# A change to a kernel

A Trainium2 kernel in raw Bass. Each change is traced through the code before it is run; then its result is given, and at the end why.

## The inputs

From the reference program:

~~~python
D_MODEL = 1024
BATCH = 1
SEQ = 1024
DEPTH = 1
CTX_LEN = 256
GRID_W = 64
D_MIX = D_MODEL
D_CONV = D_MIX // 2
D_RWKV = D_MIX - D_CONV
RWKV_HEAD = 64
RWKV_HEADS = D_RWKV // RWKV_HEAD
W_LORA = 64
A_LORA = 64
G_LORA = 128
N_DIR = 2
D_FF = ((8 * D_MODEL // 3 + 127) // 128) * 128
PROJ = 3 * D_CONV + 3 * D_RWKV + W_LORA + A_LORA + G_LORA
RMS_EPS = 1e-6
GN_EPS = 64e-5
DECAY_SCALE = math.exp(-0.5)
HEAD_DIM = 64
FOX_HEADS = 8
SB_HEADS = 4
POOL_GROUPS = 4
POOL_WINDOWS = (2, 4, 8, 16)
POOL_GROUP_DIM = 64
FOX_W = FOX_HEADS * HEAD_DIM
SB_W = SB_HEADS * HEAD_DIM
POOL_W = POOL_GROUPS * POOL_GROUP_DIM
D_MIX_2 = FOX_W + POOL_W + SB_W
Q_BLOCK = 128
EPS = 1e-6
NEG = -1e30
IN_SPLITS = (
    FOX_W, FOX_W, FOX_W, FOX_W,
    FOX_HEADS,
    POOL_W, POOL_W,
    SB_W, SB_W, SB_W, SB_W,
)
D_IN = sum(IN_SPLITS)
_drawn_inputs = setup_inputs
def setup_inputs(seed=0):
    out = dict(first_inputs(seed))
    for name, value in second_inputs(seed + 1).items():
        if name != "x":
            out[name + "_2"] = value
    return out
def setup_inputs(seed=0):
    import zlib
    import numpy as np
    out = dict(_drawn_inputs(seed))
    spreads = {}
    factors = {'ctx': 8.0,
     'c_ctx': 8.0,
     'ada_b': 3.484,
     'rw_w0': 2.736,
     'rw_w_up': 7.157,
     'rw_k_k': 8.0,
     'rw_k_a': 7.414,
     'rw_ln_g': 4.995,
     'rw_ln_b': 8.0,
     'ffn_conv_b': 8.0,
     'norm_g_2': 5.069,
     'q_norm_g_2': 8.0,
     'k_norm_g_2': 8.0,
     'pool_scale_2': 8.0}
    for name, (base, spread) in spreads.items():
        noise = np.random.default_rng([zlib.crc32(name.encode()), seed]).standard_normal(out[name].shape)
        drawn = base * np.exp(spread * noise) if base else spread * noise
        out[name] = __import__('jax').numpy.asarray(drawn.astype(out[name].dtype))
    for name, factor in factors.items():
        out[name] = (out[name] * factor).astype(out[name].dtype)
    return out
~~~

## The kernel

This version passes the check below. Parts that the changes do not touch are left out, as marked.

~~~python
import numpy as np
import concourse.bass as bass
import concourse.mybir as mybir
from contextlib import ExitStack
F32 = mybir.dt.float32
F32R = mybir.dt.float32r
BF16 = mybir.dt.bfloat16
ALU = mybir.AluOpType
ACT = mybir.ActivationFunctionType
P = 128
D = 1024
KD = D // P
SEQ, CTX = 1024, 256
TOK = CTX + SEQ
HEAD = 64
CH = 512
PAIRS = CH // P
NFF = 22
GRID_W = 64
GRID_H = SEQ // GRID_W
C = 64
NCTX, NSEQ = CTX // C, SEQ // C
STEPS = NCTX + NSEQ
SLOTS = STEPS + NCTX
DECAY_SCALE = float(np.exp(-0.5))
RMS_EPS, GN_EPS = 1e-6, 64e-5
BANK = 512
# ... lines 28 to 36 left out
CONS = {}
# ... lines 38 to 42 left out
NCON, NKEPT = _at, CONS["tri"][0]
# ... lines 44 to 65 left out
def product(nc, out, w_hi, w_lo, x_hi, x_lo, nk, cols):
    for k in range(nk):
        for n, (w, x) in enumerate(((w_hi, x_hi), (w_hi, x_lo), (w_lo, x_hi))):
            last = nc.tensor.matmul(out, w[:, k, :], x[:, k, cols], start=(k == 0 and n == 0),
                                    stop=(k == nk - 1 and n == 2))
    return last
def projections(nc, d, t):
# ... lines 73 to 77 left out
    JOBS = [(g, x) for g in range(3) for x in range(2)]
    NJ = len(JOBS)
# ... lines 80 to 93 left out
    TILES = [(("w", 0), None, 0), (("g", 0), None, 1), (("v", 0), None, 2), (("k", 0), ("w", 0), 0), (("r", 0), ("g", 0), 1)]
    slot = {name: s for name, _, s in TILES}
# ... lines 96 to 107 left out
    before = {name: old for name, old, _ in TILES}
# ... lines 109 to 116 left out
    with ExitStack() as st:
        sem = Sems(nc, st, "b_")
        sb = lambda n, s, dt=F32: st.enter_context(nc.sbuf_tensor("b_" + n, s, dt))
        raw = t["raw_in"]
# ... lines 121 to 130 left out
        r, k, v, kk, wa = (tmp[:, i] for i in range(5))
# ... lines 132 to 135 left out
        ops = flat[:, 0:8 * BANK].rearrange("p (s n a c) -> p s n a c", s=2, a=4, c=C)
        th = flat[:, 8 * BANK:12 * BANK].rearrange("p (s a c) -> p s a c", s=2, a=2)
        cum, pinv, kd = (flat[:, (12 + 2 * i) * BANK:(14 + 2 * i) * BANK].rearrange("p (s c) -> p s c", s=2) for i in range(3))
# ... lines 139 to 151 left out
        pre = [[t["h_spare"][:, x, :, P * i:P * (i + 1)] for i in range(2)] for x in range(2)]
        block_bank = (ps[PS_HEADS], ps[PS_NORM])
        quarter = lambda h, b: slice(HEAD * h + HEAD // 2 * b, HEAD * h + HEAD // 2 * (b + 1))
        conv_w, k_k, r_k, k_a = t["v_conv_a_w"], t["v_k_k"], t["v_r_k"], t["v_k_a"]
        cols = lambda g: slice(GROUPS[g][0], GROUPS[g][0] + GROUPS[g][1])
        seq = lambda g: slice(BANK * (g - 1), BANK * g)
        width = lambda g: GROUPS[g][1]
        job = lambda m, j: m * NJ + (j + 1)
        block = st.enter_context(nc.Block())
        @block.sync
        def _(sp):
            def load_w(name):
                i = tile_no[name]
                sp.wait_ge(sem("lo"), i)
                sp.dma_start(raw, d["w1"][i]).then_inc(sem("raw"), 16)
            def store_job(m, j):
                g, x = JOBS[j]
# ... lines 169 to 176 stand in the diff
            def store_vt(m):
                sp.wait_ge(sem("vt"), m * 3 + 3)
                for c in range(2):
                    for h in range(2):
                        rows, heads = slice(C * c, C * c + C), slice(HEAD * h, HEAD * h + HEAD)
                        for s0, n in ((0, STEPS), (STEPS, NCTX)):
                            dst = d["vts"][s0:s0 + n, heads, m, :].rearrange("(j c) s v -> c s j v", c=2)[c]
                            sp.dma_start(dst, vt[rows, 0:n // 2, heads]).then_inc(sem("vt_stored"), 16)
            def store_conv(c):
                sp.wait_ge(sem("read_d"), dve_read[("cb", c, 2)])
                sp.dma_start(d["mixd"][:, c], y).then_inc(sem("conv_stored"), 16)
            def load_lora(m):
                if m:
                    sp.wait_ge(sem("p_lora"), m * NJ)
# ... lines 191 to 213 left out
            sp.dma_start(d["sgs"], sq[:, 0:SEQ]).then_inc(sem("sg_stored"), 16)
# ... lines 215 to 235 left out
                load_w(("v", n + 1) if n + 1 < PAIRS else ("cx", n))
                store_vt(n)
                store_conv(c)
            m = PAIRS - 1
# ... lines 240 to 246 stand in the diff
                    sp.dma_start(pre[x][i], d["ops"][x, :, slot:slot + 2, :, C:3 * C].rearrange("p j q z -> p (j q) z")).then_inc(sem(f"pre{x}{i}"), 16)
            store_job(m, 2)
            store_bonus(m)
            store_job(m, 3)
            store_job(m, 4)
            for i in range(2):
                for x in range(2):
                    sp.wait_ge(sem(f"raw_blocks{x}"), i + 1)
                    for h in range(2):
                        for b in range(2):
# ... lines 257 to 267 stand in the diff
        @block.tensor
        def _(pe):
            def sums(g):
# ... lines 271 to 289 left out
                        mm = nc.tensor.matmul(modps[:, n, :], mod_rows[:, P * n:P * (n + 1)], t["c_ident"][0:2, 0:2], start=True, stop=True)
# ... lines 291 to 342 left out
                                 stop=True).then_inc(sem("p_norms"), 1)
            def scan_blocks(x, i):
                pe.wait_ge(sem(f"pre{x}{i}"), 16)
# ... lines 346 to 359 stand in the diff
            for g in (1, 2):
                dense("w", 0, g)
                dense("g", 0, g)
# ... lines 363 to 424 left out
        def _(act):
# ... lines 426 to 429 left out
                act.wait_ge(sem("raw"), 16 * (i + 1))
# ... lines 431 to 451 left out
                        act.wait_ge(sem("made"), job(m, 2 * g + 1))
# ... lines 453 to 474 left out
                    act.wait_ge(sem("made"), job(m, j - 2))
# ... lines 476 to 481 left out
                act.wait_ge(sem("cum"), job(m, j))
# ... lines 483 to 529 left out
            for x, g in (("w", 0), ("w", 1), ("g", 1), ("w", 2), ("g", 2)):
                src = there(x, 0, g)
# ... lines 532 to 615 left out
        def _(pool):
# ... lines 617 to 625 left out
            def parts(m, j):
                g, x = JOBS[j]
                s, n = j % 2, width(g)
                pool.wait_ge(sem("cum"), job(m, j))
                TT(th[:, s, 0, 0:n], cum[:, s, 0:n], th[:, s, 0, 0:n], ALU.subtract).then_inc(sem("cex"), 1)
                pool.wait_ge(sem("kk"), m * 3 + (g + 1))
# ... lines 632 to 673 left out
        def _(dve):
# ... lines 675 to 691 left out
            def sums(m, j):
# ... lines 693 to 695 left out
                flat = [cum[:, s, 0:n], t["c_reset"][:, x, 0:n], th[:, s, 0, 0:n]]
                out, reset, data = flat if x == 0 else [a[:, ::-1] for a in flat]
                nc.vector.tensor_tensor_scan(out, reset, data, 0.0, ALU.mult, ALU.add).then_inc(sem("cum"), 1)
                TS(kd[:, s, 0:n], th[:, s, 1, 0:n], k_a[:, m:m + 1], ka1[:, m:m + 1], ALU.mult, ALU.add).then_inc(sem("km"), 1)
            def products(m, j):
                g, x = JOBS[j]
                s, (at, n) = j % 2, GROUPS[g]
# ... lines 703 to 720 stand in the diff
                    dve.wait_ge(sem("made"), job(n - 1, 2 * g + 1))
                elif g == 0:
                    dve.wait_ge(sem("sg_stored"), 16)
                TS(kk[:, cols(g)], k[:, cols(g)], k_k[:, n:n + 1], None, ALU.mult).then_inc(sem("kk_raw"), 1)
                dve.wait_ge(sem("kk_raw"), n * 3 + (g + 1))
                TT(sq[:, cols(g)], kk[:, cols(g)], kk[:, cols(g)], ALU.mult).then_inc(sem("sq"), 1)
            def normed(n, g):
# ... lines 728 to 732 left out
                TT(kk[:, cols(g)], kk[:, cols(g)], rn[:, cols(g)], ALU.mult).then_inc(sem("kk"), 1)
# ... lines 734 to 883 left out
def scan(nc, d, t):
    DIRS, HEADS = range(2), range(2)
    ROWS = [slice(HEAD * h, HEAD * h + HEAD) for h in HEADS]
# ... lines 887 to 893 stand in the diff
        ring = lambda n, s, many: [[sb(f"{n}{x}{i}", s) for i in range(many)] for x in DIRS]
        hc = sb("hc", [P, KD // 2, 2, SEQ], F32R)
        op_ring = ring("op", [P, PAIRS, 4 * C], 3)
        op = [[slot[:].rearrange("p q (a c) -> p a q c", a=4) for slot in op_ring[x]] for x in DIRS]
        bk = ring("bk", [P, PAIRS, 2, C], 2)
        y = sb("y", [P, PAIRS, SEQ])
        with ExitStack() as early:
            pre_ring = [[early.enter_context(nc.sbuf_tensor(f"c_pre{x}{i}", [P, 2, PAIRS, 2 * C], F32)) for i in range(2)] for x in DIRS]
# ... lines 902 to 904 left out
        vz = ring("vz", [P, 2, PAIRS, C], 3)
        lm = ring("lm", [P, 2, PAIRS, 2, C], 2)
        ud = ring("ud", [P, BATCH, PAIRS, C], 2)
        td = ring("td", [P, BATCH, PAIRS, C], 2)
        sc = ring("sc", [P, PAIRS, C], 2)
        yd, = zip(*ring("yd", [P, PAIRS, HB], 1))
        gg, = zip(*ring("gg", [P, PAIRS, C], 1))
        s1, = zip(*ring("s1", [P, PAIRS, C], 1))
        pre = [[slot[:].rearrange("p j q (a c) -> p a j q c", a=2) for slot in pre_ring[x]] for x in DIRS]
        raw, = zip(*ring("raw", [P, BATCH, PAIRS, C], 1))
        nb = sb("nb", [P, HB * (HB + 1)])
        ui = sb("ui", [P, HB * (HB + 1)])
        ti = sb("ti", [P, HB, HB])
        mul = sb("mul", [P, 2048])
        wi = sb("wi", [P, HB // 2 * HB // 2])
        bank = [[st.enter_context(nc.psum_tensor(f"c_ps{x}{n}", [P, BANK], F32)) for n in range(4)] for x in DIRS]
        S = lambda name, x: sem(f"{name}{x}")
        half = lambda ap, w=0: ap[:, PAIRS * C * w:PAIRS * C * (w + 1)].rearrange("p (q c) -> p q c", q=PAIRS)
        quad = lambda ap: ap[:].rearrange("p (q w c) -> p q w c", q=PAIRS, w=2)
        first = lambda ap: ap[:, 0:PAIRS * HB].rearrange("p (q c) -> p q c", q=PAIRS)
        z_out = lambda x, h: half(bank[x][2 + h], 1)
        slot_of = lambda x, s: (s, SLOTS - 1 - s)[x]
# ... lines 927 to 933 stand in the diff
        pres = {s: 2 * ((s + 10) // BATCH) + (s + 10) % BATCH for s in range(STEPS)
                if (s + 10) % BATCH < 2 and (s + 10) // BATCH < NBATCH}
        block = st.enter_context(nc.Block())
        @block.sync
        def _(sp):
            def wait(name, x, value):
                if value > 0:
                    sp.wait_ge(S(name, x), value)
            def load(x, u):
                slot = slot_of(x, u)
# ... lines 944 to 950 stand in the diff
                done = sem(f"w1_raw{n}") if n < 3 else t["ahead"](f"w1_{n}")
                sp.dma_start(w1_raw[:, n % 2], d["w_out"][n // 2][:, n % 2, 0:KD // 2]).then_inc(done, 16)
            def load_conv():
                for k in range(KD // 2):
                    sp.dma_start(hc[:, k, 1].bitcast(F32), d["mixd"][:, k]).then_inc(sem(f"hc{k}"), 16)
            def load_pre(i):
                for x in DIRS:
                    wait("p_pre", x, i - 3)
                    slot = min(slot_of(x, 2 * i), slot_of(x, 2 * i + 1))
                    sp.dma_start(pre_ring[x][i % 2][:].rearrange("p j q z -> p (j q) z"),
                                 d["ops"][x, :, slot:slot + 2, :, C:3 * C].rearrange("p j q z -> p (j q) z")).then_inc(S(f"pre{i % 2}_", x), 16)
            def store_raw(T):
                for x in DIRS:
                    wait("raw", x, 2 * T)
# ... lines 965 to 968 left out
            def load_blocks(T):
                if T:
                    sp.wait_ge(sem("pb"), 128 * T)
                    sp.wait_ge(sem("w_last"), T)
                sp.dma_start(nb[:, 0:HB * HB], d["pb"][T].rearrange("x h b n r c -> (x h b n) (r c)")).then_inc(sem("nb"), 16)
            def store_blocks(T):
                sp.wait_ge(sem("ui"), T + 1)
                sp.dma_start(d["ub"][T].rearrange("x h b n r c -> (x h b n) (r c)"), ui[:, 0:HB * HB]).then_inc(sem("ub"), 16)
                sp.wait_ge(sem("ti"), T + 1)
                sp.dma_start(d["tb"][T].rearrange("x h b n r c -> (x h b n) (r c)"), ti[:].rearrange("p r c -> p (r c)")).then_inc(sem("tb"), 16)
            def load_inverse(T):
                def of_diag(x, src):
                    for h in HEADS:
                        for b in range(2):
                            sp.dma_start(ud[x][T % 2][quarter(h, b), :, :, cols32(b)].rearrange("p j q c -> p (j q) c"),
# ... lines 984 to 990 stand in the diff
                sp.wait_ge(sem("ub"), 16 * (T + 1))
                of_level(1, d["ub"])
                of_diag(0, d["ub"])
                sp.wait_ge(sem("tb"), 16 * (T + 1))
                of_level(0, d["tb"])
                of_diag(1, d["tb"])
            def step(s):
                for x in DIRS:
                    if s + 2 < STEPS:
# ... lines 1000 to 1011 left out
                if s == 11:
                    for x in DIRS:
                        wait("p_pre", x, 2 * NBATCH - 2)
# ... lines 1015 to 1019 left out
                if s in pres:
                    if pres[s] % 2:
                        store_raw(pres[s] // 2)
                    if pres[s] + 2 < 2 * NBATCH:
                        load_pre(pres[s] + 2)
            load_blocks(0)
            for x in DIRS:
                load(x, 0)
            load_pre(2)
# ... lines 1029 to 1034 stand in the diff
            load_blocks(1)
            sp.wait_ge(sem("clear"), 1)
            store_blocks(0)
            load_inverse(0)
            load_pre(6)
            load_pre(7)
            for s in range(STEPS):
# ... lines 1042 to 1079 stand in the diff
                wait(f"inv{u // BATCH % 2}_", x, 96 * (u // BATCH // 2 + 1))
                j = place(x, u)
# ... lines 1082 to 1089 stand in the diff
                j = place(x, u)
                for q in range(PAIRS):
                    for h in HEADS:
# ... lines 1093 to 1165 stand in the diff
                if more:
                    both_dirs(last_u, u)
        @block.scalar
        def _(act):
            def wait(name, x, value):
                if value > 0:
                    act.wait_ge(S(name, x), value)
            def copy(out, src, scale=1.0):
                return nc.scalar.activation(out, src, ACT.Copy, scale=scale)
            def blocks(x, i):
                wait("p_pre", x, i - 1)
                if i >= 4:
                    act.wait_ge(sem("pb"), 128 * (i // 2 - 1))
                j = i % 2 * 2
                copy(raw[x][:, j:j + 2].rearrange("p j q c -> p (j q c)"), bank[x][3][:]).then_inc(S("raw", x), 1)
            def token_major(x, u):
                wait("p_bk", x, u + 1)
                copy(bk[x][u % 2][:].rearrange("p q h c -> p (q h c)"), bank[x][0][:]).then_inc(S("bk", x), 1)
            def level_y(x, u):
                wait("p_yd", x, u + 1)
                copy(yd[x][:], first(bank[x][0])).then_inc(S("yd", x), 1)
            def last_u(x, u):
                wait("p_u", x, u + 1)
                for h in HEADS:
                    a = copy(ud[x][u // BATCH % 2][quarter(h, x), place(x, u), :, cols32(1 - x)],
                             first(bank[x][3])[quarter(h, x)], -1.0)
                a.then_inc(S("u", x), 1)
            def chain_g(x, s):
                wait("p_g", x, s + 1)
                copy(gg[x][:], half(bank[x][2])).then_inc(S("gg", x), 1)
# ... lines 1196 to 1202 stand in the diff
                copy(y[:, :, tokens(x, s)], half(bank[x][2], 1)).then_inc(S("yo", x), 1)
            def both_dirs(part, *a):
                for x in DIRS:
                    part(x, *a)
            both_dirs(token_major, 0)
            for i in (2, 3, 4, 5):
                both_dirs(blocks, i)
            both_dirs(level_y, 0)
            both_dirs(last_u, 0)
            for s in range(STEPS):
                u, more = s + 1, s + 1 < STEPS
                if more:
# ... lines 1215 to 1226 left out
        def _(dve):
            TT, TS, STT = nc.vector.tensor_tensor, nc.vector.tensor_scalar, nc.vector.scalar_tensor_tensor
            def wait(name, x, value):
                if value > 0:
                    dve.wait_ge(S(name, x), value)
            def chain_y(x, s):
                wait("p_y", x, s + 1 - NCTX)
                wait("yo", 1 - x, 2 * MET - 1 - s - NCTX + 1)
                part = y[:, :, tokens(x, s)]
                TT(part, part, half(bank[x][2], 1), ALU.add).then_inc(S("yo", x), 1)
# ... lines 1237 to 1239 left out
                tick[0] += 1
                dve.wait_ge(sem("inv_op"), tick[0])
            def triangles(x, u):
                wait("p_lm", x, u + 1)
# ... lines 1244 to 1249 stand in the diff
                TT(sc[x][1 - s % 2][:], s1[x][:], bc(t["pend"][:, x, slot_of(x, s)], 2, C), ALU.mult).then_inc(S("sc", x), 1)
            def tiles(buf, m, row, col):
                n, size = HB // (2 * m), 2 * m * (HB + 1)
                start = row * HB + col
                part = buf[:, 0:n * size].rearrange("p (b z) -> p b z", z=size)
                end = start + m * HB
                if end > size:
                    return buf[:, start:end].rearrange("p (b i c) -> p b i c", b=1, c=HB)[:, :, :, 0:m]
                return part[:, :, start:end].rearrange("p b (i c) -> p b i c", c=HB)[:, :, :, 0:m]
            def dot(out, left, right, negate):
                rows, js, cols = *left.shape[1:], right.shape[2]
# ... lines 1261 to 1263 left out
            def dots(out, left, right, negate):
# ... lines 1265 to 1268 left out
                for j in range(m):
                    last = TT(cube(term(j)), bc(left[:, :, :, j], 3, m), bc(right[:, :, j], 2, m), ALU.mult)
# ... lines 1271 to 1277 left out
            def blocks(T, part):
                m = HB // 2
                w = wi[:].rearrange("p (i k) -> p i k", i=m)
                top, low = slice(0, m // 2), slice(m // 2, m)
                n12, u11, u12, u22 = (tiles(*a)[:, 0] for a in ((nb, m, 0, m), (ui, m, 0, 0), (ui, m, 0, m), (ui, m, m, m)))
                w8 = wi[:, 0:2 * 64].rearrange("p (b i k) -> p b i k", b=2, i=8)
                if part == 0:
                    dve.wait_ge(sem("nb"), 16 * (T + 1))
                    if T:
                        dve.wait_ge(sem("ub"), 16 * T)
                        dve.wait_ge(sem("ti"), T)
                    diag = lambda buf: buf[:, 1:HB * HB:2 * (HB + 1)]
                    done(TS(diag(ui), diag(nb), -1.0, None, ALU.mult))
                    for z in (2, 4):
                        n = HB // (2 * z)
                        flat_w = wi[:, 0:n * z * z]
                        dots(flat_w, tiles(nb, z, 0, z), tiles(ui, z, z, z), True)
                        dots(tiles(ui, z, 0, z), tiles(ui, z, 0, 0), flat_w.rearrange("p (b i k) -> p b i k", b=n, i=z), False)
                    for b in range(2):
                        dot(w8[:, b], tiles(nb, 8, 0, 8)[:, b], tiles(ui, 8, 8, 8)[:, b], False)
                if part == 1:
                    for b in range(2):
                        dot(tiles(ui, 8, 0, 8)[:, b], tiles(ui, 8, 0, 0)[:, b], w8[:, b], True)
                    dot(w[:, :, top], n12[:, :, top], u22[:, top, top], False)
                if part == 2:
                    dot(w[:, :, low], n12, u22[:, :, low], False)
                    dve.sem_inc(sem("w_last"), 1)
                    dot(u12[:, low], u11[:, low, low], w[:, low], True)
                if part == 3:
                    dot(u12[:, top], u11[:, top], w, True)
                    dve.sem_inc(sem("ui"), 1)
# ... lines 1309 to 1323 left out
            for s in range(STEPS):
# ... lines 1325 to 1333 left out
                T, part = (s + 7) // BATCH, (s + 7) % BATCH
# ... lines 1335 to 1337 left out
        def _(pool):
# ... lines 1339 to 1353 left out
def mix_up(nc, d, t):
    G = range(2)
    CONV = KD // 2
    PLAIN = 2
    ROWS = GRID_H // 2
    cols = lambda g: slice(BANK * g, BANK * (g + 1))
    UP_FIRST = [(0, 0), (1, 0), (0, 1), (1, 1)]
    with ExitStack() as st:
        sem = Sems(nc, st, "e_")
        sb = lambda n, s, dt=F32: st.enter_context(nc.sbuf_tensor("e_" + n, s, dt))
# ... lines 1364 to 1373 left out
        raw = sb("raw_up", [P, 2, KD, P])
# ... lines 1375 to 1398 left out
        FIRST = (A11, A12, S1, A22)
        made = lambda slot, i: i + 1 if slot in FIRST else i - PLAIN + 1
# ... lines 1401 to 1426 left out
        def _(sp):
# ... lines 1428 to 1437 left out
            sp.dma_start(sg, d["sgs"]).then_inc(sem("gate_in"), 16)
# ... lines 1439 to 1441 left out
                sp.dma_start(bonus[j], d["mixd"][:, CONV + j]).then_inc(sem(f"bonus_in{j}"), 16)
# ... lines 1443 to 1481 left out
        def _(pe):
# ... lines 1483 to 1613 left out
        def _(act):
# ... lines 1615 to 1654 left out
                act.wait_ge(sem("pre"), KD * g + k + 1)
# ... lines 1656 to 1695 left out
                    act.wait_ge(sem("raw"), 16 * i)
# ... lines 1697 to 1699 left out
                    act.wait_ge(sem("pre"), 2 * KD)
# ... lines 1701 to 1811 left out
                    pool.wait_ge(sem("raw"), 16 * i)
# ... lines 1813 to 1910 left out
                    ).then_inc(sem("pre"), 1)
# ... lines 1912 to 2079 left out
    z_hi, z_lo, z_raw, raw = mem["z_hi"], mem["z_lo"], mem["z_raw"], t["raw_down"]
# ... lines 2081 to 2091 left out
    cols = lambda g: slice(BANK * g, BANK * (g + 1))
# ... lines 2093 to 2103 left out
    grid, acc, act_g, last = t["grid"], t["conv_sum"], mem["gated"], NFF - 1
# ... lines 2105 to 2127 left out
        rows = slice(2 * n, 2 * n + 2)
        sp.dma_start(x[:, rows, cols(g)], d["x1s"][:, rows, cols(g)]).then_inc(sem(f"x_in{g}"), 16)
    def store_x3(sp, g, n):
        rows = slice(2 * n, 2 * n + 2)
# ... lines 2132 to 2324 left out
    TT, STT = nc.vector.tensor_tensor, nc.vector.scalar_tensor_tensor
# ... lines 2326 to 2425 left out
def attention(nc, d, t):
    QT = SEQ // P
    SB, FOX = 2, 4
# ... lines 2429 to 2433 left out
    FF, PX, PG = "ff", ("px0", "px1"), ("pg0", "pg1")
    AHEAD = [(FF, 0), (PX[0], 0), (PG[0], 0), (PX[1], 0), (PG[1], 0)]
    START = [(FF, 0), (PX[0], 0), (FF, 1), (PX[0], 1)]
    TILES = [n for n, _ in AHEAD] + [f"{n}{m}" for m in range(TURNS) for n in "qkvg"]
# ... lines 2438 to 2450 left out
    cols = lambda g: slice(BANK * g, BANK * (g + 1))
    head = lambda h: slice(HEAD * h, HEAD * (h + 1))
    keys = lambda p: P * (p + 1)
    parts = lambda p: [(at, min(keys(p), at + BANK)) for at in range(0, keys(p), BANK)]
# ... lines 2455 to 2461 left out
    with ExitStack() as st:
        sem = Sems(nc, st, "g_")
        sb = lambda n, s, dt=F32: st.enter_context(nc.sbuf_tensor("g_" + n, s, dt))
        x, raw_down = t["x"], t["raw_down"]
        raw = raw_down[:, :, 0:KD]
        w_hi, w_lo = ([t["w_2"][:, :, 2 * P * i + P * a:2 * P * i + P * (a + 1)] for i in range(2)] for a in range(2))
        with nc.sbuf_tensor("g_z_hi", [P, NFF, BANK], F32R) as z_hi:
# ... lines 2469 to 2494 left out
        sc, px = logits, pt[:].rearrange("p x b c -> p x (b c)")
# ... lines 2496 to 2539 left out
                sp.wait_ge(down["sem"](f"w_lo{w}"), down["units"] // 2)
# ... lines 2541 to 2551 left out
            sp.wait_ge(sem("cum"), 1)
# ... lines 2553 to 2593 left out
        def _(pe):
            def bank_free(c):
                if c > 3:
                    pe.wait_ge(sem("read"), c - 3 if c <= NAHEAD else c)
# ... lines 2598 to 2618 left out
                pe.wait_ge(sem("read"), chunk[(f"v{m}", g)] + 1)
# ... lines 2620 to 2636 left out
                    pe.wait_ge(sem("read"), chunk[(f"k{n}", p // 4)] + 1)
# ... lines 2638 to 2649 left out
            def turn_weights(i, h):
# ... lines 2651 to 2655 left out
                src = s2 if n < FOX else sc
# ... lines 2657 to 2683 left out
                    pe.wait_ge(sem("read"), len(CHUNKS))
# ... lines 2685 to 2726 left out
            pe.wait_ge(sem("read"), NAHEAD)
# ... lines 2728 to 2754 left out
        def _(act):
# ... lines 2756 to 2770 left out
            def gate(n, g, dst):
                src = there(n, g)
                A(dst[:, cols(g)], src, ACT.Tanh, scale=0.5)
                A(sq[:, 0, cols(g)], src, ACT.Copy).then_inc(sem("read"), 1)
# ... lines 2775 to 2783 left out
                      ).then_inc(sem("read"), 1)
# ... lines 2785 to 2794 left out
                    A(vt[m % 2][:, 4 * g:4 * g + 4].rearrange("p b c -> p (b c)"), there(f"t{m}", g), ACT.Copy).then_inc(sem("read"), 1)
# ... lines 2796 to 2799 left out
                        act.wait_ge(sem("read"), chunk[(("sq", "sk")[x] + str(m), 1)] + 1)
# ... lines 2801 to 2826 left out
            act.wait_ge(down["sem"]("x3_stored"), 64)
# ... lines 2828 to 2830 left out
            def read_ff(g):
                src = there(FF, g)
# ... lines 2833 to 2835 left out
                A(px[:, j, cols(g)], there(PX[j], g), ACT.Copy).then_inc(sem("read"), 1)
            read_ff(0)
            read_px(0, 0)
            act.wait_ge(down["sem"]("w_lo1"), down["units"] // 2)
# ... lines 2840 to 2845 left out
            act.wait_ge(sem("read"), 3)
# ... lines 2847 to 2887 left out
        def _(pool):
# ... lines 2889 to 2896 left out
            pool.wait_ge(down["sem"]("w_lo0"), down["units"] // 2)
# ... lines 2898 to 2930 left out
        def _(dve):
# ... lines 2932 to 2935 left out
                dve.wait_ge(sem("read"), chunk[(FF, 1)] + 1)
# ... lines 2937 to 2941 left out
                nc.vector.tensor_tensor_scan(v[0:8], ones(SEQ)[0:8], q[1][0:8], 0.0, ALU.mult, ALU.add).then_inc(sem("cum"), 1)
            def pooled(j):
                x, mean, run = px[:, j], rstd[:, 0], s2[:].rearrange("p x s -> p (x s)")
                dve.wait_ge(sem("read"), chunk[(PX[j], 1)] + 1)
                nc.vector.tensor_tensor_scan(run[:, RIM:RIM + SEQ], ones(SEQ), x, 0.0, ALU.mult, ALU.add).then_inc(sem("run"), 1)
                dve.wait_ge(sem("run"), j + 1)
                for h, win in enumerate(W_POOL[j]):
                    rows = head(h)
# ... lines 2950 to 2958 left out
                dve.wait_ge(sem("read"), chunk[(n, g)] + 1)
# ... lines 2960 to 2966 left out
                    dve.wait_ge(down["sem"]("x3_stored"), 128)
                STT(out=out, in0=halves(pb[1 + j][:]), scalar=half_scale[:, j:j + 1], in1=halves(gs[j][:]), op0=ALU.mult,
                    op1=ALU.mult).then_inc(sem("out"), 1)
            def squared(m, p):
                x, g = p // 2, p % 2
                src = (q, k)[x][m % 2]
                dve.wait_ge(sem("read"), chunk[(f"{AT[p][0]}{m}", g)] + 1)
                dve.wait_ge(sem("silu"), 2 + 2 * m)
                TT(sq[:, x, cols(g)], src[:, cols(g)], src[:, cols(g)], ALU.mult).then_inc(sem(f"squared{x}"), 1)
            def normed(m, p):
# ... lines 2977 to 2981 left out
                src = (q, k)[x][m % 2][:, cols(g)]
# ... lines 2983 to 3093 left out
            add_part(PARTS - 2)
            add_part(PARTS - 1)
            for f in range(PARTS):
                add_final(f)
# ... lines 3098 to 3104 stand in the diff
def program(nc):
    d = {n: nc.dram_tensor(n, s, F32, kind="ExternalInput").ap() for n, s in DRAM_IN.items()}
    d.update({n: nc.dram_tensor(n, s, F32, kind="Internal").ap() for n, s in SCRATCH.items()})
    d["out"] = nc.dram_tensor("out", [KD, P, SEQ], F32, kind="ExternalOutput").ap()
    with ExitStack() as whole:
        ahead = Sems(nc, whole, "ahead_")
        keep = lambda st, n, s, dt=F32, **k: st.enter_context(nc.sbuf_tensor(n, s, dt, **k))[:]
# ... lines 3112 to 3121 left out
        with ExitStack() as mixer:
            t["con_mixer"] = keep(mixer, "con_mixer", [P, NCON - NKEPT], side="right")
            tri, reset = (t["con_mixer"][:, CONS[n][0] - NKEPT:sum(CONS[n]) - NKEPT] for n in ("tri", "reset"))
# ... lines 3125 to 3160 left out
def constants():
    row, col = np.arange(P)[:, None], np.arange(P)[None, :]
    s, u = (np.arange(P) % C)[:, None], np.arange(C)[None, :]
    tri = lambda keep: keep.astype(np.float32)
# ... lines 3165 to 3171 stand in the diff
    parts["invcount"] = (1.0 / np.minimum(np.arange(16)[None, None, :] + 1, win)).reshape(P, 32)
    parts["invwin"] = (1.0 / win).reshape(P, 2)
    return np.concatenate([parts[n].astype(np.float32) for n in CONS], 1)
def kernel(**a):
    import concourse.bacc as bacc
    from concourse.bass_utils import run_bass_kernel_spmd
    a = {n: np.asarray(x) for n, x in a.items()}
# ... lines 3179 to 3188 left out
    vec = {"norm1_g": column(a["norm1_g"][0]), "norm2_g": column(a["norm2_g"][0]), "final_g": column(a["final_g"]),
# ... lines 3190 to 3194 left out
           "qg": np.tile(a["q_norm_g_2"][0], 2)[:, None], "kg": np.tile(a["k_norm_g_2"][0], 2)[:, None],
# ... lines 3196 to 3201 left out
    FF = 28
# ... lines 3203 to 3224 left out
~~~

## The check

Each version is built for the chip and then run in the instruction-level simulator with its race detector on. The run must end, and the outputs must be finite and agree with the reference within bounds. A version can fail by a data race, a semaphore race, a deadlock, NaN or inf, wrong values, a read of memory that it has not written, or a refusal by the build. The simulator fills memory that was never written with NaN and refuses most reads of bytes that still belong to an earlier tile.

## Change 1, to the kernel above

~~~diff
--- before.py
+++ after.py
@@ -169,8 +169,9 @@
                 at, n = GROUPS[g]
                 s0 = at // C if g or x == 0 else STEPS
                 sp.wait_ge(sem("made"), job(m, j))
-                sp.dma_start(d["ops"][x, :, s0:s0 + n // C, m],
-                             ops[:, j % 2, 0:n // C].rearrange("p s a c -> p s (a c)")).then_inc(sem(f"ops_stored{j % 2}"), 16)
+                for to, rows in (((slice(0, P), slice(0, P)),) if x == 0 else ((slice(0, HEAD), slice(HEAD, P)), (slice(HEAD, P), slice(0, HEAD)))):
+                    sp.dma_start(d["ops"][x, to, s0:s0 + n // C, m],
+                                 ops[rows, j % 2, 0:n // C].rearrange("p s a c -> p s (a c)")).then_inc(sem(f"ops_stored{j % 2}"), 16)
             def store_bonus(m):
                 sp.wait_ge(sem("bonus"), m * 2 + 2)
                 sp.dma_start(d["mixd"][:, m + PAIRS], rkk).then_inc(sem("bonus_stored"), 16)
@@ -240,7 +241,7 @@
             load_w(("cb", m))
             sp.wait_ge(sem("chunk"), chunk[("k", m, 0)] + 1)
             for j in range(2):
-                sp.wait_ge(sem(f"ops_stored{j}"), 16 * (NJ // 2 * m + 1))
+                sp.wait_ge(sem(f"ops_stored{j}"), 16 * (1 + j) * (NJ // 2 * m + 1))
             for i in range(2):
                 for x in range(2):
                     slot = 2 * i if x == 0 else SLOTS - 2 - 2 * i
@@ -257,11 +258,13 @@
                             sp.dma_start(d["pb"][0, x, h, b, 2 * PAIRS * i:2 * PAIRS * (i + 1)].rearrange("n r c -> r n c"),
                                          pre[x][i][quarter(h, b), :, C // 2 * b:C // 2 * (b + 1)]).then_inc(sem("pb"), 16)
             store_job(m, 5)
+            sp.dma_start(d["pends"], t["pend"][:, 1]).then_inc(sem("pend"), 16)
             store_conv(m)
             sp.wait_ge(sem("pb"), 256)
+            sp.wait_ge(sem("pend"), 16)
             sp.wait_ge(sem("sg_stored"), 16)
             for j in range(2):
-                sp.wait_ge(sem(f"ops_stored{j}"), 16 * NJ // 2 * PAIRS)
+                sp.wait_ge(sem(f"ops_stored{j}"), 16 * (1 + j) * NJ // 2 * PAIRS)
             sp.wait_ge(sem("vt_stored"), 128 * PAIRS)
             sp.wait_ge(sem("bonus_stored"), 16 * PAIRS)
             sp.wait_ge(sem("conv_stored"), 16 * PAIRS)
@@ -346,14 +349,13 @@
                 pe.wait_ge(sem("bonus"), 2 * PAIRS)
                 if i:
                     pe.wait_ge(sem(f"raw_blocks{x}"), i)
-                still, moving = (1, 0) if x == 0 else (0, 1)
                 src = pre[x][i].rearrange("p (j q) (a c) -> p j q a c", j=2, a=2)
                 out = block_bank[x][:].rearrange("p (j q c) -> p j q c", j=2, q=PAIRS)
                 for j in range(2):
                     for q in range(PAIRS):
                         for h in range(2):
-                            rows = slice(HEAD * h, HEAD * (h + 1))
-                            mm = nc.tensor.matmul(out[rows, j, q], src[rows, j, q, still], src[rows, j, q, moving], start=True, stop=True)
+                            rows, of = slice(HEAD * h, HEAD * (h + 1)), slice(HEAD * (h ^ x), HEAD * ((h ^ x) + 1))
+                            mm = nc.tensor.matmul(out[rows, j, q], src[of, j, q, 1], src[of, j, q, 0], start=True, stop=True)
                 mm.then_inc(sem(f"p_blocks{x}"), 1)
             modulations()
             dense("w", 0, 0)
@@ -703,18 +705,18 @@
                 dve.wait_ge(sem("km"), job(m, j))
                 TT(kd[:, s, 0:n], kd[:, s, 0:n], k[:, cols(g)], ALU.mult).then_inc(sem("kd"), 1)
                 if m or j >= 2:
-                    dve.wait_ge(sem(f"ops_stored{j % 2}"), (m * (NJ // 2) + j // 2) * 16)
+                    dve.wait_ge(sem(f"ops_stored{x}"), (m * (NJ // 2) + j // 2) * 16 * (1 + x))
                 dve.wait_ge(sem("powers"), job(m, j))
                 s0 = at // C if g or x == 0 else STEPS
                 TS(t["pend"][:, x, s0:s0 + n // C, m:m + 1], cum[:, s, (C - 1, 0)[x]:n:C].unsqueeze(2), 1.0, None, ALU.mult)
                 made, by_slot = ops[:, s, 0:n // C], lambda ap: ap.rearrange("p (n c) -> p n c", c=C)
-                TT(made[:, :, 0], by_slot(r[:, cols(g)]), by_slot(cum[:, s, 0:n]), ALU.mult)
+                TT(made[:, :, (0, 3)[x]], by_slot(r[:, cols(g)]), by_slot(cum[:, s, 0:n]), ALU.mult)
                 dve.wait_ge(sem("kk"), m * 3 + (g + 1))
-                TT(made[:, :, 1], by_slot(kk[:, cols(g)]), by_slot(th[:, s, 0, 0:n]), ALU.mult)
+                TT(made[:, :, (1, 2)[x]], by_slot(kk[:, cols(g)]), by_slot(th[:, s, 0, 0:n]), ALU.mult)
                 dve.wait_ge(sem("b"), job(m, j))
-                TT(made[:, :, 2], by_slot(th[:, s, 1, 0:n]), by_slot(pinv[:, s, 0:n]), ALU.mult)
+                TT(made[:, :, (2, 1)[x]], by_slot(th[:, s, 1, 0:n]), by_slot(pinv[:, s, 0:n]), ALU.mult)
                 dve.wait_ge(sem("kd"), job(m, j))
-                TT(made[:, :, 3], by_slot(kd[:, s, 0:n]), by_slot(pinv[:, s, 0:n]), ALU.mult).then_inc(sem("made"), 1)
+                TT(made[:, :, (3, 0)[x]], by_slot(kd[:, s, 0:n]), by_slot(pinv[:, s, 0:n]), ALU.mult).then_inc(sem("made"), 1)
             def keys(n, g):
                 dve.wait_ge(sem("read_a"), act_read[("k", n, g)])
                 if n:
@@ -887,7 +889,9 @@
     BATCH = 4
     NBATCH = STEPS // BATCH
     HB = C // 2
-    R, KK, B, K = range(4)
+    R, KK = (0, 3), (1, 2)
+    W_R, W_KK = (0, 1), (1, 0)
+    PAIR_RK, PAIR_BK = (slice(0, 2), slice(2, 4)), (slice(2 * C, 4 * C), slice(0, 2 * C))
     with ExitStack() as st:
         sem = Sems(nc, st, "c_")
         sb = lambda n, s, dt=F32: st.enter_context(nc.sbuf_tensor("c_" + n, s, dt))
@@ -927,7 +931,9 @@
         place = lambda x, u: u // 2 % 2 * 2 + (u % 2, 1 - u % 2)[x]
         quarter = lambda h, b: slice(HEAD * h + HB * b, HEAD * h + HB * (b + 1))
         cols32 = lambda b: slice(HB * b, HB * (b + 1))
-        OF_B, OF_K = ROWS
+        OF_B, OF_K = ROWS, ROWS[::-1]
+        state = lambda x, h: ROWS[h ^ x]
+        level = lambda x: slice(OF_B[x].start + HB * x, OF_B[x].start + HB * (x + 1))
         has_y = lambda s: s >= NCTX
         MET = NCTX + NSEQ // 2
         tokens = lambda x, s: slice(C * (slot_of(x, s) - NCTX), C * (slot_of(x, s) - NCTX + 1))
@@ -944,7 +950,7 @@
                 wait("p_s", x, u - 2)
                 wait("p_y", x, u - 2 - NCTX)
                 sp.dma_start(op_ring[x][u % 3][:], d["ops"][x, :, slot]).then_inc(S(f"loaded{u % 3}_", x), 16)
-                sp.dma_start(vz[x][u % 3][OF_K], d["vts"][slot].rearrange("(h p) q v -> p h (q v)", h=2)).then_inc(S(f"loaded{u % 3}_", x), 16)
+                sp.dma_start(vz[x][u % 3][OF_K[x]], d["vts"][slot].rearrange("(h p) q v -> p h (q v)", h=2)).then_inc(S(f"loaded{u % 3}_", x), 16)
             def load_w1(n):
                 if n >= 2:
                     sp.wait_ge(sem("w1_lo"), n - 1)
@@ -984,7 +990,7 @@
                                          src[T, x, h, b].rearrange("n r c -> r n c")).then_inc(S(f"inv{T % 2}_", x), 16)
                 def of_level(x, src):
                     for h in HEADS:
-                        sp.dma_start(td[x][T % 2][quarter(0, x), :, :, cols32(h)].rearrange("p j q c -> p (j q) c"),
+                        sp.dma_start(td[x][T % 2][level(x), :, :, cols32(h)].rearrange("p j q c -> p (j q) c"),
                                      src[T, x, h, x].rearrange("n r c -> r n c")).then_inc(S(f"inv{T % 2}_", x), 16)
                 for x in DIRS:
                     wait("p_z", x, BATCH * (T - 1))
@@ -1029,6 +1035,8 @@
             load_pre(3)
             for x in DIRS:
                 load(x, 1)
+            for h in HEADS:
+                sp.dma_start(t["pend"][ROWS[h], 1], d["pends"][ROWS[1 - h]]).then_inc(sem("pend"), 16)
             load_pre(4)
             load_pre(5)
             store_raw(1)
@@ -1042,38 +1050,35 @@
                 step(s)
         @block.tensor
         def _(pe):
-            def heads(out, *pairs):
-                for q in range(PAIRS):
-                    for n, (still, moving) in enumerate(pairs):
-                        for rows in ROWS:
-                            last = nc.tensor.matmul(out[rows, q], still[rows, q], moving[rows, q],
-                                                    start=(n == 0), stop=(n == len(pairs) - 1))
-                return last
             def wait(name, x, value):
                 if value > 0:
                     pe.wait_ge(S(name, x), value)
-            def blocks(x, i):
-                wait(f"pre{i % 2}_", x, 16 * (i // 2))
-                wait("raw", x, i - 2)
-                still, moving = (1, 0) if x == 0 else (0, 1)
-                src, out = pre[x][i % 2], bank[x][3][:].rearrange("p (j q c) -> p j q c", j=2, q=PAIRS)
+            def blocks(i):
+                for x in DIRS:
+                    wait(f"pre{i % 2}_", x, 16 * (i // 2))
+                    wait("raw", x, i - 2)
+                out = [bank[x][3][:].rearrange("p (j q c) -> p j q c", j=2, q=PAIRS) for x in DIRS]
                 for j in range(2):
-                    mm = heads(out[:, j], (src[:, still, j], src[:, moving, j]))
-                mm.then_inc(S("p_pre", x), 1)
+                    for q in range(PAIRS):
+                        for h, rows in enumerate(ROWS):
+                            mm = [nc.tensor.matmul(out[x][rows, j, q], pre[x][i % 2][state(x, h), 1, j, q], pre[x][i % 2][state(x, h), 0, j, q],
+                                                   start=True, stop=True) for x in DIRS]
+                for x in DIRS:
+                    mm[x].then_inc(S("p_pre", x), 1)
             def token_major(x, u):
                 wait(f"loaded{u % 3}_", x, (u // 3 + 1) * 32)
                 wait("lm", x, 2 * u)
                 wait("yd", x, u)
                 out = bank[x][0][:].rearrange("p (q c) -> p q c", q=PAIRS)
                 for q in range(PAIRS):
-                    mm = nc.tensor.transpose(out[:, q], op_ring[x][u % 3][:, q, B * C:(K + 1) * C], t["c_ident"])
+                    mm = nc.tensor.transpose(out[:, q], op_ring[x][u % 3][:, q, PAIR_BK[x]], t["c_ident"])
                 mm.then_inc(S("p_bk", x), 1)
             def triangles(x, u):
                 wait("bk", x, u + 1)
                 for q in range(PAIRS):
-                    for h, rows in enumerate(ROWS):
-                        mm = nc.tensor.matmul(quad(bank[x][h])[:, q], op_ring[x][u % 3][rows, q, B * C:(K + 1) * C], op[x][u % 3][rows, R:B, q],
-                                              start=True, stop=True)
+                    for h in HEADS:
+                        mm = nc.tensor.matmul(quad(bank[x][h])[:, q], op_ring[x][u % 3][state(x, h), q, PAIR_BK[x]],
+                                              op[x][u % 3][state(x, h), PAIR_RK[x], q], start=True, stop=True)
                 mm.then_inc(S("p_lm", x), 1)
             def level_y(x, u):
                 wait("lm", x, 2 * u + 2)
@@ -1082,8 +1087,8 @@
                 for q in range(PAIRS):
                     for h in HEADS:
                         mm = nc.tensor.matmul(first(bank[x][0])[quarter(h, 1 - x), q],
-                                              lm[x][u % 2][quarter(0, x), h, q, 1, cols32(1 - x)],
-                                              td[x][u // BATCH % 2][quarter(0, x), j, q, cols32(h)], start=True, stop=True)
+                                              lm[x][u % 2][level(x), h, q, W_KK[x], cols32(1 - x)],
+                                              td[x][u // BATCH % 2][level(x), j, q, cols32(h)], start=True, stop=True)
                 mm.then_inc(S("p_yd", x), 1)
             def last_u(x, u):
                 wait("yd", x, u + 1)
@@ -1093,73 +1098,86 @@
                         mm = nc.tensor.matmul(first(bank[x][3])[quarter(h, x), q], yd[x][quarter(h, 1 - x), q],
                                               ud[x][u // BATCH % 2][quarter(h, 1 - x), j, q, cols32(1 - x)], start=True, stop=True)
                 mm.then_inc(S("p_u", x), 1)
-            def chain_g_values(x, s):
-                wait("lm", x, 2 * s + 2)
-                wait("s1", x, s)
-                wait("yo", x, s - NCTX)
+            def chain_g_values(s):
+                for x in DIRS:
+                    wait("lm", x, 2 * s + 2)
+                    wait("s1", x, s)
+                    wait("yo", x, s - NCTX)
                 for q in range(PAIRS):
                     for h, rows in enumerate(ROWS):
-                        mm = nc.tensor.matmul(half(bank[x][2])[rows, q], lm[x][s % 2][OF_K, h, q, 1], vz[x][s % 3][OF_K, h, q],
-                                              start=(q == 0), stop=False)
-                mm.then_inc(S("p_gv", x), 1)
-            def chain_g_state(x, s):
-                wait("p_gv", x, s + 1)
-                wait("sc", x, s + 1)
-                for q in range(PAIRS):
-                    for rows in ROWS:
-                        mm = nc.tensor.matmul(half(bank[x][2])[rows, q], op[x][s % 3][rows, KK, q], sc[x][s % 2][rows, q],
-                                              start=False, stop=(q == PAIRS - 1))
-                mm.then_inc(S("p_g", x), 1)
-            def chain_z(x, s):
-                wait("u", x, s + 1)
-                wait("gg", x, s + 1)
+                        mm = [nc.tensor.matmul(half(bank[x][2])[rows, q], lm[x][s % 2][OF_K[x], h, q, W_KK[x]], vz[x][s % 3][OF_K[x], h, q],
+                                               start=(q == 0), stop=False) for x in DIRS]
+                for x in DIRS:
+                    mm[x].then_inc(S("p_gv", x), 1)
+            def chain_g_state(s):
+                for x in DIRS:
+                    wait("p_gv", x, s + 1)
+                    wait("sc", x, s + 1)
                 for q in range(PAIRS):
                     for h, rows in enumerate(ROWS):
-                        mm = nc.tensor.matmul(z_out(x, h)[OF_B, q], ud[x][s // BATCH % 2][rows, place(x, s), q], gg[x][rows, q], start=True, stop=True)
-                mm.then_inc(S("p_z", x), 1)
+                        mm = [nc.tensor.matmul(half(bank[x][2])[rows, q], op[x][s % 3][state(x, h), KK[x], q], sc[x][s % 2][state(x, h), q],
+                                               start=False, stop=(q == PAIRS - 1)) for x in DIRS]
+                for x in DIRS:
+                    mm[x].then_inc(S("p_g", x), 1)
+            def chain_z(s):
+                for x in DIRS:
+                    wait("u", x, s + 1)
+                    wait("gg", x, s + 1)
+                for q in range(PAIRS):
+                    for h, rows in enumerate(ROWS):
+                        mm = [nc.tensor.matmul(z_out(x, h)[OF_B[x], q], ud[x][s // BATCH % 2][rows, place(x, s), q], gg[x][rows, q],
+                                               start=True, stop=True) for x in DIRS]
+                for x in DIRS:
+                    mm[x].then_inc(S("p_z", x), 1)
             def chain_s(x, s):
                 wait("zc", x, s + 1)
                 for q in range(PAIRS):
-                    for h, rows in enumerate(ROWS):
-                        mm = nc.tensor.matmul(half(bank[x][2])[rows, q], bk[x][s % 2][:, q, h], vz[x][s % 3][:, h, q], start=True, stop=True)
+                    for h in HEADS:
+                        mm = nc.tensor.matmul(half(bank[x][2])[state(x, h), q], bk[x][s % 2][:, q, h ^ x], vz[x][s % 3][:, h, q], start=True, stop=True)
                 mm.then_inc(S("p_s", x), 1)
-            def chain_y(x, s):
-                wait("s1", x, s + 1)
-                out = half(bank[x][2], 1)
-                for q in range(PAIRS):
-                    for rows in ROWS:
-                        nc.tensor.matmul(out[rows, q], sc[x][s % 2][rows, q], op[x][s % 3][rows, R, q], start=(q == 0), stop=False)
+            def chain_y(s):
+                for x in DIRS:
+                    wait("s1", x, s + 1)
+                out = [half(bank[x][2], 1) for x in DIRS]
                 for q in range(PAIRS):
                     for h, rows in enumerate(ROWS):
-                        mm = nc.tensor.matmul(out[rows, q], vz[x][s % 3][:, h, q], lm[x][s % 2][:, h, q, 0], start=False, stop=(q == PAIRS - 1))
-                mm.then_inc(S("p_y", x), 1)
+                        for x in DIRS:
+                            nc.tensor.matmul(out[x][rows, q], sc[x][s % 2][state(x, h), q], op[x][s % 3][state(x, h), R[x], q],
+                                             start=(q == 0), stop=False)
+                for x in DIRS:
+                    for q in range(PAIRS):
+                        for h, rows in enumerate(ROWS):
+                            mm = nc.tensor.matmul(out[x][rows, q], vz[x][s % 3][:, h, q], lm[x][s % 2][:, h, q, W_R[x]], start=False, stop=(q == PAIRS - 1))
+                    mm.then_inc(S("p_y", x), 1)
             def both_dirs(part, *a):
                 for x in DIRS:
                     part(x, *a)
             both_dirs(token_major, 0)
             both_dirs(triangles, 0)
             for i in (2, 3, 4, 5):
-                both_dirs(blocks, i)
+                blocks(i)
             for x in DIRS:
                 wait("raw", x, 4)
             both_dirs(level_y, 0)
             both_dirs(last_u, 0)
             for s in range(STEPS):
                 u, more = s + 1, s + 1 < STEPS
-                both_dirs(chain_g_values, s)
+                chain_g_values(s)
                 if more:
                     both_dirs(token_major, u)
-                both_dirs(chain_g_state, s)
+                chain_g_state(s)
                 if more:
-                    both_dirs(triangles, u)
-                both_dirs(chain_z, s)
+                    triangles(0, u)
+                chain_z(s)
+                if more:
+                    triangles(1, u)
                 both_dirs(chain_s, s)
                 if s in pres:
-                    both_dirs(blocks, pres[s])
+                    blocks(pres[s])
                 if more:
                     both_dirs(level_y, u)
                 if has_y(s):
-                    both_dirs(chain_y, s)
+                    chain_y(s)
                 if s in pres:
                     for x in DIRS:
                         wait("raw", x, pres[s] - 1)
@@ -1196,7 +1214,7 @@
             def chain_z(x, s):
                 wait("p_z", x, s + 1)
                 for h in HEADS:
-                    a = copy(vz[x][s % 3][OF_B, h], z_out(x, h)[OF_B], -1.0)
+                    a = copy(vz[x][s % 3][OF_B[x], h], z_out(x, h)[OF_B[x]], -1.0)
                 a.then_inc(S("zc", x), 1)
             def chain_y(x, s):
                 wait("p_y", x, s + 1 - NCTX)
@@ -1244,6 +1262,8 @@
                 for h in HEADS:
                     TT(lm[x][u % 2][:, h], quad(bank[x][h]), bc(t["c_tri"][:, x], 1, PAIRS), ALU.mult).then_inc(S("lm", x), 1)
             def chain_s(x, s):
+                if s == 0 and x == 1:
+                    dve.wait_ge(sem("pend"), 32)
                 wait("p_s", x, s + 1)
                 TT(s1[x][:], sc[x][s % 2][:], half(bank[x][2]), ALU.add).then_inc(S("s1", x), 1)
                 wait("s1", x, s + 1)
@@ -3098,7 +3118,7 @@
 DRAM_IN = {"vecs": [P, NVEC], "consts": [P, NCON], "xT": [P, KD, SEQ], "ctxT": [P, KD, CTX], "ada": [KD, P, 16 * P], "ada_rows": [32, P, D], "c_in": [1, D],
            "w1": [26, P, KD, P], "lora": [PAIRS, P, 2, P], "g_up": [P, CH], "w_out": [4, P, 2, KD, P],
            "w_ffn": [NFF, P, 2, KD, P], "w_down": [KD, P, NFF, P], "w2": [38, P, KD, P], "w_pool": [4, HEAD, HEAD],}
-SCRATCH = {"ops": [2, P, SLOTS, PAIRS, 4 * C], "vts": [SLOTS, P, PAIRS, C], "mixd": [P, KD, SEQ], "sgs": [P, SEQ],
+SCRATCH = {"ops": [2, P, SLOTS, PAIRS, 4 * C], "vts": [SLOTS, P, PAIRS, C], "mixd": [P, KD, SEQ], "sgs": [P, SEQ], "pends": [P, SLOTS, PAIRS],
            "zs": [NFF, P, SEQ], "x1s": [P, KD, SEQ], "x3s": [P, KD, SEQ], "mix2": [2, P, KD, SEQ], "cums": [8, SEQ],
            "pb": [STEPS // 4, 2, 2, 2, 4 * PAIRS, C // 2, C // 2], "ub": [STEPS // 4, 2, 2, 2, 4 * PAIRS, C // 2, C // 2],
            "tb": [STEPS // 4, 2, 2, 2, 4 * PAIRS, C // 2, C // 2]}
@@ -3165,7 +3185,7 @@
     parts = {"ident": np.eye(P), "ones": np.ones((P, P)), "headones": tri(row // HEAD == col // HEAD),
              "negcausal": -1e30 * tri(col > row), "negstrict": -1e30 * tri(col >= row)}
     before = [s < u, s > u]
-    parts["tri"] = np.concatenate([tri(m) for b in before for m in (b | (s == u), b)], 1)
+    parts["tri"] = np.concatenate([tri(m) for x, b in enumerate(before) for m in ((b | (s == u), b), (b, b | (s == u)))[x]], 1)
     first = np.tile(np.arange(C), BANK // C)[None, :]
     parts["reset"] = np.concatenate([np.repeat(tri(first != e), P, 0) for e in (0, C - 1)], 1)
     win = np.array([[2] * HEAD + [4] * HEAD, [8] * HEAD + [16] * HEAD]).T[:, :, None]
~~~

### Trace

1. The hunks, in order.
 - `store_job`: x=1 stores its ops in two row-swapped DMAs, on `ops_stored1`.
 - The waits before `pre` scale by `(1 + j)`.
 - Tail of sync: a new store of `t["pend"][:, 1]` to `d["pends"]` on `pend`; final counts scaled.
 - `scan_blocks`: operand rows `h ^ x`, operands 1 and 0.
 - `products`: the four fields are reversed for x=1; the wait is on `ops_stored{x}`.
 - `scan` constants: `R, KK, W_*, PAIR_*`, `OF_B, OF_K`, `state`, `level`.
 - The `vz` load rows and the `td` rows move.
 - New load of `t["pend"][ROWS[h], 1]`.
 - PE: `blocks`, `chain_g_values`, `chain_g_state`, `chain_z` and the first pass of `chain_y` interleave directions, and `triangles(1, u)` moves behind `chain_z(s)`, in banks `bank[x][0..3]`.
 - ACT `chain_z` rows; a DVE wait for `pend` 32.
 - `SCRATCH` gains `pends`; `tri` masks are swapped for x=1.

2. Do the store counts agree? NJ=6 and JOBS gives j%2 = x. For x=1 each job adds 32. `products` waits `(m * (NJ // 2) + j // 2) * 16 * (1 + x)`: m=0, j=3 waits 32, one job; m=1, j=1 waits 96, three jobs; m=3, j=5 waits 11·32=352. At each wait the next job of that parity is not yet made, so only the wanted increments can arrive. The pre wait at m=3 is 32·10=320, the ten x=1 jobs through (3,1); (3,3) is issued later. The final wait is 32·12=384, and 192 for x=0. These counts close.

3. Is the field order consistent? For x=1 `made` holds K,B,KK,R at 0..3. `C:3 * C` gives B,KK. The old x=1 operands were still=KK, moving=B; the new 1 and 0 give KK and B. `R=(0,3)`, `KK=(1,2)`, `PAIR_RK[1]=slice(2,4)` gives KK,R, so `W_KK=0`, `W_R=1`. The mask for x=1 is `(b, b | eq)`, strict for KK and inclusive for R. `PAIR_BK[1]=slice(0,2C)` puts K on output rows 0:64 and B on 64:128, matching `OF_K[1]=ROWS[0]`, `OF_B[1]=ROWS[1]`. Consistent.

4. Do heads stay matched? x=1 DRAM rows 0:64 hold head 1. `state(1,0)=ROWS[1]` fetches head 0. The transpose puts that row half in `bk[:, q, 1]`, read as `h ^ x`. `chain_s` writes head 0 to rows 64:128, and `sc` is read there by `chain_g_state` and `chain_y`, whose outputs return to natural rows. The values match.

5. `level(1)` is 64+32=96 to 128: the second half of the B rows. `of_level` fills `td` on the same rows for both `cols32(h)` before the `inv` wait. The Trainium skill's TensorE page allows row starts 0/32/64/96, so the operand is legal.

6. Can different row tiles meet in a bank quadrant? The PSUM page says two TensorE writes from different row tiles of one tiling mode there raise a collision. `chain_g_values` x=1 uses row half 0 for both heads, then `chain_g_state` uses `h ^ 1`; `wait("p_gv", x, s + 1)` separates them. `chain_z` uses tile h but writes `bank[x][2 + h]`, one tile per bank. Next, `blocks` writes bank 3; `chain_s` has already waited `zc`.

7. `blocks` x=1 now comes from the opposite row half, while `last_u` writes bank 3 from half h. Is something between them? At the start `wait("raw", x, 4)` covers blocks 2 to 5. In the loop `wait("raw", x, pres[s] - 1)`, with block i giving raw count i-1, proves that ACT has read that block. Covered.

8. Does interleaving damage accumulation? q=0 starts rows h in its two quadrants; q=1..3 overwrite their own columns without start. In `chain_y` the second pass uses start False after all q. `zc`, `s1`, `gg` and `yo` precede the bank's next use. `mm[x].then_inc` sits on that direction's last matmul, and the PSUM page states that matmuls complete in program order.

9. Does moving `triangles(1, u)` behind `chain_z(s)` lock? `chain_z` needs `u` s+1 and `gg` s+1, both from work issued earlier. `triangles(1)` needs `bk`, whose transpose is already issued, and it still precedes `chain_s`. The full DVE and ACT loops are left out; the printed waits show no cycle.

10. Who orders pend? The final `pend` column write precedes `made` on DVE, and `store_job(m, 5)` waits `made` at job(3,5)=24. SP then stores and waits 16. In scan two loads add 32, and `dve.wait_ge(sem("pend"), 32)` precedes the first x=1 multiply. Partition rows are swapped as step 4 needs. The ordering holds.

11. Are all bytes of `t["pend"][:, 1]` written? The writer uses `s0 = at // C if g or x == 0 else STEPS`. For x=1, g=0: slots 20..23. The sequence groups begin after CTX=256, so g=1 writes 4..11 and g=2 writes 12..19. That covers 4..23 of SLOTS=24. For x=0, slots 0..19 are covered, but in the other direction's column.

12. So x=1 slots 0..3, 16 fp32 per partition, have no printed writer. The old reader used `slot_of(1, s)` = 23-s, from 23 down to 4, and never touched them. The new DMA `d["pends"], t["pend"][:, 1]` reads all 24. A clear of `pend` could only sit in left-out lines; the printed lines need none. The NaN would be copied to `d["pends"]` and back and never used in arithmetic, so values would stay right; the read itself is of unwritten memory.

13. Would anything fail sooner? `d["pends"]` matches [P, 24, 4], and the parentheses of the `for to, rows` tuple balance. Nothing earlier fails. Reordering, row tiles, counts and layout all hold; the unwritten slots read by the pend store stand out, on every schedule. The forecast is a refused read at that store. The remaining doubt is a hidden clear, or a check that lets a DMA carry unused NaN.

Verdict before the run: it reads memory that it has not written, or goes out of bounds (chance of passing: 40 in 100).

### Result

The version read memory that it had not written, or went out of bounds.

~~~text
RuntimeError: Attempt to read data for sbuf tensor pend (id: 13) accessed memory that's partially uninitialized
~~~

## Trying a fix

Steps 11 and 12 found this fault. The message's `pend` is `t["pend"]`: slots 0 to 3 of column 1 have no printed writer, yet the new store reads all 24. Both copies must cover only slots `NCTX` to 23; otherwise the loads would read unwritten bytes of `d["pends"]`.

~~~diff
--- before.py
+++ after.py
@@ -259,5 +259,5 @@
                                          pre[x][i][quarter(h, b), :, C // 2 * b:C // 2 * (b + 1)]).then_inc(sem("pb"), 16)
             store_job(m, 5)
-            sp.dma_start(d["pends"], t["pend"][:, 1]).then_inc(sem("pend"), 16)
+            sp.dma_start(d["pends"][:, NCTX:SLOTS], t["pend"][:, 1, NCTX:SLOTS]).then_inc(sem("pend"), 16)
             store_conv(m)
             sp.wait_ge(sem("pb"), 256)
@@ -1037,5 +1037,5 @@
                 load(x, 1)
             for h in HEADS:
-                sp.dma_start(t["pend"][ROWS[h], 1], d["pends"][ROWS[1 - h]]).then_inc(sem("pend"), 16)
+                sp.dma_start(t["pend"][ROWS[h], 1, NCTX:SLOTS], d["pends"][ROWS[1 - h], NCTX:SLOTS]).then_inc(sem("pend"), 16)
             load_pre(4)
             load_pre(5)
~~~

The store now reads slots 4 to 23, which the three groups of x=1 write for every `m`, and the loads read exactly what it stored. `slot_of(1, s)` runs from 23 down to 4, so the scan needs no other slot. Each DMA still adds 16, so the waits for 16 and 32 stand. The first failure stopped before `scan`, so a race or a wrong operand among its many reordered matmuls could still show; the trace makes that the smaller risk. Chance of passing: 82 in 100.

The patched version passed the check.

The run confirms that with both copies limited to slots 4 to 23 the check accepts the version, which was not run on a chip. The patch cures the fault: the program no longer copies the four unwritten slots. It adds no wait and gives up no part of the change. Slots 0 to 3 of `d["pends"]` stay allocated but unused. The two hunks were run only together, so neither is proven alone.

## Why change 1 failed

The rule that decides the case is the check's own: a version fails by "a read of memory that it has not written". A plain DMA such as this store reads every byte that its source names, whether or not a later instruction uses it. Before the change these lines were safe because no printed line copied `pend`, and `chain_s` reads it by index through `slot_of(x, s)`.

On a chip the stray bytes lie inside an allocated tensor; they would be copied to DRAM and back into slots 0 to 3, which the printed `slot_of(1, s)` reader does not use. By the code only the checker objects; not run on a chip.

The trace in hindsight. The forecast before the run was right. Step 12 decided it, on the slot arithmetic of step 11, and both hold. Step 11 took the group bounds from `CTX` and `C`, since `GROUPS` is left out; step 9 rested partly on the left-out engine loops. The result settles both closing doubts of step 13: no hidden clear covers all of those slots, and the simulator does refuse a DMA that only carries unused bytes. The patched version keeps the reordering, row swaps and counts of steps 2 to 10, so the check accepts them; that settles nothing about the chip.

To carry over. When a change copies a whole buffer that was formerly read only by index, list the slots its writers fill for each direction and compare them with the copied range. Values that no later instruction uses still count as read by the copy.
